# A change to a kernel

A Trainium2 kernel in raw Bass. Each change is traced through the code before it is run; then its result is given, and at the end why.

## The inputs

From the reference program:

~~~python
D_MODEL = 1024
BATCH = 1
SEQ = 256
DEPTH = 1
GRID_W = 64
CTX_LEN = 256
ATT_HEADS = 16
ATT_KV_HEADS = 4
ATT_HEAD_DIM = 64
ATT_GROUP = ATT_HEADS // ATT_KV_HEADS
WINDOW = 128
ATT_BLOCK = 128
ROPE_BASE = 10000.0
ATT_SCALE = ATT_HEAD_DIM ** -0.5
ML_HEADS = 4
ML_QK_DIM = 128
ML_V_DIM = 256
ML_CHUNK = 128
D_FF = 2816
CONV_W = 3
EPS = 1e-6
NEG_INF = -1e30
ATT_Q_W = ATT_HEADS * ATT_HEAD_DIM
ATT_KV_W = ATT_KV_HEADS * ATT_HEAD_DIM
ML_QK_W = ML_HEADS * ML_QK_DIM
ML_V_W = ML_HEADS * ML_V_DIM
ML_GATE_W = 2 * 2 * ML_HEADS
IN_SPLITS = (ATT_Q_W, ATT_KV_W, ATT_KV_W, ML_QK_W, ML_QK_W, ML_V_W, ML_V_W, ML_GATE_W, D_MODEL, D_MODEL)
IN_W = ATT_Q_W + 2 * ATT_KV_W + 2 * ML_QK_W + 2 * ML_V_W + ML_GATE_W + 2 * D_MODEL
DEPTH_2 = 2
HEAD_DIM = 64
H_FOX = 8
H_SB = 8
N_HEADS = H_FOX + H_SB
MIX_WIDTH = N_HEADS * HEAD_DIM
ATTN_IN = 3 * MIX_WIDTH + H_FOX
CONV_WIDTH = D_MODEL
CONV_K = 3
FFN_CONV_K = 3
Q_BLOCK = 128
N_ATTN = (DEPTH_2 + 1) // 2
def setup_inputs(seed=0):
    out = dict(first_inputs(seed))
    for name, value in second_inputs(seed + 1).items():
        if name != "x":
            out[name + "_2"] = value
    return out
def setup_inputs(seed=0):
    import zlib
    import numpy as np
    out = dict(_drawn_inputs(seed))
    spreads = {}
    factors = {'norm1_w': 8.0,
     'q_norm_w': 8.0,
     'k_norm_w': 8.0,
     'attn_sink': 8.0,
     'ml_norm_w': 25.28,
     'norm2_w': 7.335,
     'conv_b': 7.72,
     'attn_norm_2': 2.929,
     'fox_q_gain_2': 23.746,
     'fox_k_gain_2': 8.0,
     'sb_q_gain_2': 39.201,
     'sb_k_gain_2': 35.077,
     'conv_norm_2': 8.0,
     'ffn_norm_2': 8.0}
    for name, (base, spread) in spreads.items():
        noise = np.random.default_rng([zlib.crc32(name.encode()), seed]).standard_normal(out[name].shape)
        drawn = base * np.exp(spread * noise) if base else spread * noise
        out[name] = jnp.asarray(drawn.astype(out[name].dtype))
    for name, factor in factors.items():
        out[name] = (out[name] * factor).astype(out[name].dtype)
    return out
~~~

## The kernel

This version passes the check below. Parts that the changes do not touch are left out, as marked.

~~~python
import concourse.bass as bass
from concourse import mybir
from contextlib import ExitStack
import numpy as np
P = 128
D = 1024
KC = D // P
T = 256
HD = 64
FF = 2816
NF = FF // P
RING = 6
NEG = -1e30
EPS = 1e-6
W_IN_JOBS = (["mk"] * 4 + ["mq"] * 4 + ["mv"] * 4 + ["ak"] * 2 + ["mv"] * 4 + ["av"] * 2 + ["aq"] * 8 + ["mo"] * 8
# ... lines 16 to 24 left out
MOD_FIRST = 2 * KC
GM0 = W_IN_JOBS.index("gm")
STREAM = [("mod", n) for n in range(MOD_FIRST)] + [("w", s) for s in range(GM0)]
# ... lines 28 to 47 left out
C_IDENT, C_ONES, C_MASKA, C_SELQ = 0, 128, 256, 384
C_KEEP = 512
# ... lines 50 to 62 left out
A_KT, A_QT, A_V, A_AK, A_AV, A_AQ, A_MO, A_WORK = 0, 2048, 3072, 7168, 8192, 9216, 11264, 13312
A_END = A_WORK + 3584
GATE_P = 100
def build(nc, xc_d, crow_d, params_d, const_d, const1_d, const2_d, wgate_d, wf_d, stream_d, out_d):
# ... lines 67 to 69 left out
    with ctx:
# ... lines 71 to 77 left out
        X = sb("X", [P, KC, 2 * T])
        Hh = sb("Hh", [P, KC, 2 * T], f32r)
        Hl = sb("Hl", [P, KC, 2 * T], f32r)
# ... lines 81 to 83 left out
        K0 = sb("k0", [P, C_KEEP])
        KX = sb("kx", [P, C1_N])
        PR = sb("params", [P, N_PARAMS])
# ... lines 87 to 90 left out
        ROWS = sb("rows", [P, 768])
        NG = sb("ng", [P, 2, T])
        PS = ctx.enter_context(nc.psum_tensor("ps", [P, 8, 512], f32))
        ident = K0[:, C_IDENT:C_IDENT + P]
        ones = K0[:, C_ONES:C_ONES + P]
        maskA = K0[:, C_MASKA:C_MASKA + P]
        def pr(name, a=0, b=None, rows=slice(None)):
            lo, hi = PC[name]
            return PR[rows, lo + a:(hi if b is None else lo + b)]
        def ar(at, n, rows=slice(None)):
            return AR[rows, at:at + n]
# ... lines 102 to 107 left out
        moT = ar(A_MO, 2048).rearrange("p (b t) -> p b t", b=8)
        gaT = ar(A_V, 2048).rearrange("p (b t) -> p b t", b=8)
        gmT = ar(A_V + 2048, 2048).rearrange("p (b t) -> p b t", b=8)
        attN = ar(A_KT, 2048).rearrange("p (q n) -> p q n", q=2)
        mlN = X[:, :, T:2 * T]
        sq = ar(A_V, 4096).rearrange("p (k t) -> p k t", k=KC)
        work = ar(A_WORK, 3584)
# ... lines 115 to 158 left out
        S = {n: sem(n) for n in (
            "silu_c", "mod_acc", "sq_ready", "y0_done", "hh_done", "wg_hi", "evac_a", "gate_act", "em_done", "qk_sq",
            "row_act", "ctx_exp", "lat_exp", "ml_sq", "ml_act", "att_exp", "sink_act", "sig_done", "t_hi",
            "down_hi", "centre", "silu_done", "f_act", "sb_l", "sb_w", "fox_exp", "t2_hi", "cu_c", "mix_t",
            "x_ready", "newton", "h32_done", "hl_done", "small", "mod_ready", "evac_v", "gate_add", "gate_lf",
            "rows_ready", "em_arg", "ut_ready", "row_v", "rq_done", "arg_done", "pmul_done", "comb_done",
# ... lines 165 to 174 left out
        def _(sp):
            def load(r, m=None):
                if r >= RING:
                    kind, n = STREAM[r - RING]
# ... lines 179 to 186 left out
                src = stream_d[r] if m is None else stream_d[bass.ds(r + RING * m, 1)].rearrange("a p n -> p (a n)")
                sp.dma_start(raw[:, r % RING, :], src).then_inc(raw_in[r % RING], 16)
# ... lines 189 to 206 left out
        def _(pool):
            pool.dma_start(crow, crow_d).then_inc(s_crow, 16)
            pool.dma_start(K0[:, :], const_d).then_inc(s_k0, 16)
            pool.dma_start(PR[:, :], params_d).then_inc(s_par, 16)
            pool.dma_start(KX[:, :], const1_d).then_inc(s_kx, 16)
            pool.dma_start(ar(A_KT, KC * GATE_P), wgate_d).then_inc(s_wg, 16)
            def rest(s, m=None):
                pool.wait_ge(hi_done, s + 1 if m is None else s + 1 + RING * m)
                slot, rslot = s % RING, RAW_OF_W[s] % RING
                pool.tensor_tensor(wlo[:, slot, :], raw[:, rslot, :], whi[:, slot, :].bitcast(f32),
                                   ALU.subtract).then_inc(rest_done[0], 1)
# ... lines 218 to 225 left out
            while s < S_END:
# ... lines 227 to 233 left out
                else:
                    if s == S_ATT2:
# ... lines 236 to 238 left out
                        pool.dma_start(ar(A_MO, KC * 8), wf_d).then_inc(s_wf, 16)
# ... lines 240 to 244 left out
        for q, kind in enumerate(W_IN_JOBS):
            if kind in ("mv", "av"):
                gp_bank.append(None)
                gp_before.append(None)
                if W_IN_JOBS[q + 1] != kind:
                    share = 2 if kind == "mv" else 1
                    _n = {"a": _n["a"] + share, "v": _n["v"] + share}
            else:
                gp_bank.append(len(_own) % 2)
                gp_before.append(_own[-2] if len(_own) >= 2 else None)
                _own.append(q)
                who = "v" if kind in ("ak", "aq") else "a"
                _n = {**_n, who: _n[who] + 1}
# ... lines 258 to 264 stand in the diff
        def splittable(q, made=MOD_FIRST):
            t = q
            while t + 1 < S_END and t < q + RING:
                if any(kind == "mod" and n >= made for kind, n in STREAM[:RAW_OF_W[t + 1] - RING + 1]):
# ... lines 269 to 271 left out
        def unit(u):
            b, half, qt = u // 4, (u // 2) % 2, u % 2
            return b, half, qt, 16 * qt + 2 * b + half
# ... lines 275 to 279 left out
        def p_lat(h):
            return work[:, 768 * (h % 2):768 * (h % 2) + 768]
        def p_ctx(h):
            return work[:, 1536 + 1024 * (h % 2):2560 + 1024 * (h % 2)].rearrange("p (d n) -> p d n", d=2)
# ... lines 284 to 289 stand in the diff
        gg = lf
        q2 = ar(0, 4096).rearrange("p (b t) -> p b t", b=16)
        v2 = ar(4096, 2048).rearrange("p (t n) -> p t n", t=2)
        o2 = ar(6144, 2048).rearrange("p (q n) -> p q n", q=2)
        sbL = [ar(8192 + 384 * i, 384) for i in range(2)]
        sbS = [ar(8960 + 384 * i, 384) for i in range(2)]
        sbB = [ar(9728 + 384 * i, 384) for i in range(2)]
        sbW = [ar(10496 + 384 * i, 384) for i in range(2)]
        wf_raw = ar(A_MO, KC * 8)
        wfh = sb("wfh", [P, KC, 8], f32r)
        wfl = sb("wfl", [P, KC, 8], f32r)
        sqr2 = [ar(11392 + 256 * i, 256) for i in range(2)]
        fr = [ar(11904 + 256 * i, 256) for i in range(5)]
# ... lines 303 to 308 stand in the diff
        def fin_bank(i):
            return (6 if i < 8 else 0) + i % 2
        FFP = {S_FFN1: ("cw0", 0), S_FFN2: ("cw1", 1), S_FFN3: ("cw2", 2)}
        @block.tensor
        def _(pe):
            def mm3(out, lh, ll, rh, rl, start, stop):
                pe.matmul(out, lh, rh, start=start, stop=False, skip_group_check=True)
                pe.matmul(out, lh, rl, start=False, stop=False, skip_group_check=True)
                return pe.matmul(out, ll, rh, start=False, stop=stop, skip_group_check=True)
            def w(s, k):
                return whi[:, s % RING, k * P:(k + 1) * P], wlo[:, s % RING, k * P:(k + 1) * P]
            def product_t(s, out, c0, n, norm=None):
                for k in range(KC):
                    if norm is not None:
                        pe.wait_ge(S["hl_done"], HU[norm] + (2 * k + 2 if norm == 0 else k + 1))
                    mm = mm3(out, *w(s, k), Hh[:, k, c0:c0 + n], Hl[:, k, c0:c0 + n], k == 0, k == KC - 1)
                mm.then_inc(blk_done, 1)
            def product_n(s, width, k0, at, norm=None):
                for c in range(D // width):
# ... lines 328 to 331 left out
                    for half in range(width // wide):
                        cols = slice(width * c + wide * half, width * c + wide * half + wide)
                        wh_, wl_ = whi[:, s % RING, cols], wlo[:, s % RING, cols]
                        for tt, (out, first) in at(half):
                            tok = slice(tt * P, tt * P + P)
                            pe.matmul(out, Hh[:, k, tok], wh_, start=k == 0 and first, stop=False,
                                      skip_group_check=True)
                            pe.matmul(out, Hl[:, k, tok], wh_, start=False, stop=False, skip_group_check=True)
                            mm = pe.matmul(out, Hh[:, k, tok], wl_, start=False, stop=k == KC - 1,
                                           skip_group_check=True)
                mm.then_inc(blk_done, 1)
            def product_k(s, rh, rl, first, last):
                for n in range(KC):
                    mm = mm3(PS[:, n // 2, (n % 2) * T:(n % 2) * T + T], *w(s, n), rh, rl,
                             first and n % 2 == 0, last)
                mm.then_inc(blk_done, 1)
            def sumsq(n):
                width, bank = (2 * T, 1) if n == 0 else (T, 4)
                for k in range(KC):
                    pe.wait_ge(S["sq_ready"], 8 * n + k + 1)
                    mm = pe.matmul(PS[:, bank, 0:width], ones, sq[:, k, 0:width], start=k == 0, stop=k == KC - 1)
                mm.then_inc(S["ss_ready"], 1)
# ... lines 354 to 360 left out
            for k in range(KC):
                pe.wait_ge(S["hl_done"], 2 * k + 2)
                mm = mm3(PS[0:GATE_P, 2, :], wgh[:, k, :], wgl[:, k, :], Hh[:, k, :], Hl[:, k, :],
                         k == 0, k == KC - 1)
            mm.then_inc(S["gates_ps"], 1)
            def gp_job(q):
                kind, bank = W_IN_JOBS[q], gp_bank[q]
                if gp_before[q] is not None:
                    before = gp_before[q]
                    if W_IN_JOBS[before] in ("ak", "aq"):
                        pe.wait_ge(S["evac_v"], gp_after[before]["v"])
                    else:
                        pe.wait_ge(S["evac_a"], gp_after[before]["a"])
                wait_rest(pe, q)
                if kind == "mv":
                    i = q - (MV_A - 3 if q <= MV_A else MV_B - 3)
                    if q == MV_A - 3:
                        pe.wait_ge(S["silu_c"], 4)
                    if q == MV_B - 3:
                        wait_evacuated(pe, MV_A)
                    product_n(q, 512, 2 * i, lambda half: [(tt, (PS[:, 4 + tt, :], True)) for tt in range(4)])
                elif kind == "av":
                    if q == AV:
                        pe.wait_ge(S["ut_ready"], 1)
                    product_n(q, 256, 4 * (q - AV), lambda half: [
                        (tt, (PS[:, 2 + tt // 2, T * (tt % 2):T * (tt % 2) + T], tt % 2 == 0)) for tt in range(4)])
                else:
                    n = 2 * T if kind in ("mk", "ak") else T
                    product_t(q, PS[:, bank, 0:n], 0, n)
            def key_query_sums(i):
                pe.wait_ge(S["qk_sq"], i + 1)
                if i < 2:
                    mm = pe.matmul(PS[0:4, 7, :], K0[:, C_SELQ + 16 * i:C_SELQ + 16 * i + 4], sqr[i % 2],
                                   start=i == 0, stop=i == 1)
                else:
                    b = i - 2
                    mm = pe.matmul(PS[0:16, 6, 0:T], K0[:, C_SELQ + 16 * b:C_SELQ + 16 * b + 16],
                                   sqr[i % 2][:, 0:T], start=b == 0, stop=b == 7)
                mm.then_inc(S["st_done"], 1)
            pe.wait_ge(s_kx, 16)
            for q in range(28):
                gp_job(q)
                if q == 10:
# ... lines 404 to 407 left out
                    for tt in range(2):
                        mm = pe.transpose(PS[:, 3, 144 + 36 * tt:180 + 36 * tt], NG[0:36, 1, P * tt:P * tt + P],
                                          ident[0:36, 0:36])
                    mm.then_inc(S["u_t"], 1)
# ... lines 412 to 417 left out
            def decay_rows(h):
# ... lines 419 to 423 left out
                for d in range(2):
                    r = 32 * d + h
                    mm = pe.matmul(PS[:, 4, T * d:T * d + T], ident[0:36, r:r + 1].broadcast_to((36, P)),
                                   NG[0:36, 0, :], start=True, stop=True)
                mm.then_inc(S["bc_done"], 1)
            def ml_scores(h):
                if h >= 1:
                    pe.wait_ge(S["pmul_done"], 6 * h)
                for st in range(4):
                    mm = pe.matmul(PS[:, 2 + st // 2, T * (st % 2):T * (st % 2) + T], kT[:, h, P * st:P * st + P],
                                   qT[:, h, :], start=True, stop=True)
                mm.then_inc(S["qk_done"], 1)
            def ml_values(h):
# ... lines 437 to 439 left out
                for d in range(2):
                    for tt in range(2):
# ... lines 442 to 447 left out
                        for i, (st, prob) in enumerate(parts):
                            a, z = i == 0, i == len(parts) - 1
                            pe.matmul(PS[:, 5 + d, T * tt:T * tt + T], prob, mV[:, st, T * h:T * h + T],
                                      start=a, stop=z)
                            mm = pe.matmul(PS[:, 7, 2 * d + tt:2 * d + tt + 1], prob, ones[:, 0:1], start=a, stop=z)
                mm.then_inc(S["pv_done"], 1)
            pe.wait_ge(S["rq_done"], 2)
            wait_evacuated(pe, MO - 1)
            for h in range(5):
                if h < 4:
                    decay_rows(h)
                    ml_scores(h)
                    gp_job(28 + 2 * h)
                if h >= 1:
                    ml_values(h - 1)
                if h < 4:
                    gp_job(29 + 2 * h)
            pe.wait_ge(S["comb_done"], 28)
            pe.wait_ge(S["c_kept"], 2)
# ... lines 467 to 472 stand in the diff
                else:
                    pe.wait_ge(S["spread_ready"], 1)
                if i < 2:
                    src, rows, sel, n = akT[:, i, :], ROWS[0:4, 256:768], spread[0:4, P * i:P * i + P], 2 * T
                else:
                    b = i - 2
                    src, rows, sel, n = aqT[:, b, :], ROWS[0:16, 0:256], spread[0:16, P * b:P * b + P], T
                pe.matmul(PS[:, 2 + i % 2, 0:T], KX[:, C1_ROT:C1_ROT + P], src[:, 0:T], start=True, stop=True)
# ... lines 481 to 487 stand in the diff
                    pe.wait_ge(S["qk_fin"], 10)
                else:
                    pe.wait_ge(S["att_exp"], u - 1)
                rows = slice(HD * half, HD * half + HD)
                bank = 2 + u % 2
                pe.matmul(PS[:, bank, :], aqT[rows, b, P * qt:P * qt + P], akT[rows, b // 4, :],
                          start=True, stop=False, skip_group_check=True)
                cols, mask = (slice(P, 2 * P), maskA) if qt == 0 else (slice(0, P), KX[:, C1_MASKB:C1_MASKB + P])
                pe.matmul(PS[:, bank, cols], ident, mask, start=False, stop=True,
                          skip_group_check=True).then_inc(S["sc_done"], 1)
            def att_transposes(u):
                pe.wait_ge(S["att_exp"], u + 1)
                if u >= 2:
                    pe.wait_ge(S["pt_done"], u - 1)
                for kt in range(4):
                    mm = pe.transpose(PS[:, 4 + u % 2, P * kt:P * kt + P], a_P[u % 3][:, P * kt:P * kt + P], ident)
                mm.then_inc(S["tr_done"], 1)
            def att_values(u):
                b, half, qt, _ = unit(u)
# ... lines 507 to 513 stand in the diff
                kv = 2 * (b // 4) + half
                for kt in range(4):
                    mm = pe.matmul(PS[:, 6 + g % 2, at:at + HD], a_PT[u % 2][:, P * kt:P * kt + P],
                                   avN[:, kt, HD * kv:HD * kv + HD], start=kt == 0, stop=kt == 3)
                mm.then_inc(S["av_done"], 1)
            for u in range(34):
                if u < 32:
                    att_scores(u)
                    if u % 4 == 0:
                        gp_job(GM0 + u // 4)
                if 1 <= u < 33:
                    att_transposes(u - 1)
# ... lines 526 to 545 stand in the diff
                wait_rest(pe, s)
                pe.wait_ge(S["down_lo"], i + 1)
                product_k(s, dh[:, i % 2, :], dl[:, i % 2, :], i == 0, i == KC - 1)
            pe.wait_ge(S["t_lo"], 2 * KC)
# ... lines 550 to 559 left out
            def ffn(f, norm):
                nf = FFN_STARTS.index(f)
# ... lines 562 to 612 left out
            for j in range(16):
# ... lines 614 to 617 left out
                if j == 1:
                    pe.wait_ge(S["wg_lo"], 2)
                    for k in range(KC):
                        mm = mm3(PS[0:8, 7, 0:T], wfh[:, k, :], wfl[:, k, :], Hh[:, k, 0:T], Hl[:, k, 0:T],
                                 k == 0, k == KC - 1)
                    mm.then_inc(S["gates2_ps"], 1)
# ... lines 624 to 630 left out
            def sb_scores(h):
                rows, b = half_of(h)
# ... lines 633 to 640 left out
            def sb_later(h):
# ... lines 642 to 644 left out
                bank = 4 + h % 2
                pe.matmul(PS[:, bank, 0:T], tri, sbS[h % 2][:, 0:T], start=True, stop=False, skip_group_check=True)
                pe.matmul(PS[:, bank, P:T], ones, sbS[h % 2][:, T:T + P], start=False, stop=True,
                          skip_group_check=True)
                pe.matmul(PS[:, bank, T:T + P], tri, sbS[h % 2][:, T:T + P], start=False, stop=True,
                          skip_group_check=True).then_inc(S["r_done"], 1)
            def sb_values(h):
                pe.wait_ge(S["sb_wm"], h + 1)
                v = slice(512 + HD * h, 512 + HD * h + HD)
                at = slice(HD * h, HD * h + HD)
                pe.matmul(PS[:, 6, at], sbW[h % 2][:, 0:P], v2[:, 0, v], start=True, stop=True)
                pe.matmul(PS[:, 7, at], sbW[h % 2][:, P:T], v2[:, 0, v], start=True, stop=False)
                pe.matmul(PS[:, 7, at], sbW[h % 2][:, T:T + P], v2[:, 1, v], start=False,
# ... lines 658 to 667 left out
                    sb_values(h - 2)
            def fox_scores(u):
                h, qt = u // 2, u % 2
                n = P * (qt + 1)
# ... lines 672 to 691 stand in the diff
                    pe.wait_ge(S["fox_pt"], u - 1)
                else:
                    pe.wait_ge(S["sb_arg"], 8)
                for kt in range(u % 2 + 1):
                    mm = pe.transpose(PS[:, 4 + u % 2, P * kt:P * kt + P], f_P[u % 3][:, P * kt:P * kt + P], ident)
                mm.then_inc(S["ft_done"], 1)
            def fox_values(u):
                h, qt = u // 2, u % 2
# ... lines 700 to 702 left out
                for kt in range(qt + 1):
                    mm = pe.matmul(PS[:, 6 + qt, HD * h:HD * h + HD], f_PT[u % 2][:, P * kt:P * kt + P],
                                   v2[:, kt, HD * h:HD * h + HD], start=kt == 0, stop=kt == qt)
                mm.then_inc(S["fv_done"], 1)
# ... lines 707 to 713 left out
            for i in (4, 5, 6, 7, 0, 1, 2, 3):
# ... lines 715 to 722 left out
                for tt in range(2):
                    mm = pe.transpose(PS[:, 4 + n % 2, P * tt:P * tt + P], o2[:, tt, P * i:P * i + P], ident)
                mm.then_inc(S["t2_ps"], 1)
# ... lines 726 to 751 left out
        def _(act):
            nxt = [0]
            def split_hi(s, m=None):
# ... lines 755 to 762 left out
                act.activation(whi[:, s % RING, :], raw[:, r % RING, :], ACT.Copy).then_inc(hi_done, 1)
# ... lines 764 to 768 left out
            for n in range(4):
                act.wait_ge(S["c_bc"], n + 1)
                act.activation(ar(A_MO + 512 * n, 512), PS[:, 4 + n, :], ACT.Silu).then_inc(S["silu_c"], 1)
# ... lines 772 to 783 left out
            def rsqrt_start(n):
                width, bank = (2 * T, 1) if n == 0 else (T, 4)
# ... lines 786 to 790 left out
            def norm_hi(n, u, shift=None):
# ... lines 792 to 794 left out
                if shift is None:
                    act.activation(out, h32[:, u % 4, :], ACT.Copy).then_inc(S["hh_done"], 1)
# ... lines 797 to 824 left out
            def evac(q, made=MOD_FIRST):
                kind, bank = W_IN_JOBS[q], gp_bank[q]
                if kind != "mv" or q in (MV_A, MV_B):
                    act.wait_ge(blk_done, q + 1)
                if kind == "mk":
                    if q == 0:
                        act.wait_ge(S["wg_lo"], 1)
                    act.activation(kT[:, q, :], PS[:, bank, :], ACT.Copy, scale=float(P) ** -0.5)\
                       .then_inc(S["evac_a"], 1)
                elif kind == "mq":
                    act.activation(qT[:, q - 4, :], PS[:, bank, 0:T], ACT.Copy).then_inc(S["evac_a"], 1)
                elif kind == "mv" and q in (MV_A, MV_B):
                    for tt in range(2):
                        at = 0 if q == MV_A else 512
                        act.activation(mV[:, tt, at:at + 512], PS[:, 4 + tt, :], ACT.Copy).then_inc(S["evac_a"], 1)
                elif kind == "av" and q > AV:
                    act.activation(avN[:, 0:2, :].rearrange("p t n -> p (t n)"), PS[:, 2, :], ACT.Copy)\
                       .then_inc(S["evac_a"], 1)
                elif kind in ("mo", "ga", "gm"):
# ... lines 844 to 850 stand in the diff
                    if i >= 2:
                        act.wait_ge(S["st_done"], i - 1)
                    else:
                        act.wait_ge(S["ut_ready"], 1)
                    act.activation(sqr[i % 2][:, 0:n], PS[:, bank, 0:n], ACT.Square).then_inc(S["qk_sq"], 1)
                splits_upto(splittable(q, made))
            for q in range(28):
                evac(q)
# ... lines 859 to 861 left out
            for i, (rows, bank, n) in enumerate(((4, 7, 2 * T), (16, 6, T))):
                y = work[0:rows, 1024 + 512 * i:1024 + 512 * i + n]
                act.wait_ge(S["st_done"], 2 if i == 0 else 10)
                act.activation(y, PS[0:rows, bank, 0:n], ACT.Ln, bias=epsc[0:rows], scale=1.0 / HD)\
# ... lines 866 to 869 left out
            for h in range(5):
                if h < 4:
                    if h >= 2:
                        act.wait_ge(S["pv_done"], h - 1)
# ... lines 874 to 879 left out
                    evac(28 + 2 * h)
                    act.activation(p_lat(h), p_lat(h), ACT.Exp).then_inc(S["lat_exp"], 1)
                if h >= 1:
                    act.wait_ge(S["comb_done"], 7 * h)
                    for tt in range(2):
                        if h > 1 or tt > 0:
                            act.wait_ge(S["ml_sq"], 2 * (h - 1) + tt)
                        act.activation(ROWJ[:, :], mlN[:, 4 * tt + h - 1, :], ACT.Square,
                                       accum_out=mss[:, 4 * tt + h - 1:4 * tt + h]).then_inc(S["ml_sq"], 1)
                if h < 4:
                    evac(29 + 2 * h)
            act.wait_ge(S["ml_sq"], 8)
# ... lines 892 to 901 stand in the diff
                if u >= 3:
                    act.wait_ge(S["tr_done"], u - 2)
                act.activation(a_P[u % 3], PS[:, 2 + u % 2, :], ACT.Exp, bias=nmx[:, col:col + 1],
                               accum_out=rsum[:, col:col + 1]).then_inc(S["att_exp"], 1)
                if u % 4 == 1:
                    evac(GM0 + u // 4, MOD_FIRST + u)
# ... lines 908 to 922 stand in the diff
                    act.wait_ge(blk_done, S_BRANCH + 3 * (i - 2) + 5)
                act.activation(dh[:, i % 2, :], work[:, 1536 + 256 * (i % 2):1792 + 256 * (i % 2)], ACT.Copy)\
                   .then_inc(S["down_hi"], 1)
                splits_upto(S_BRANCH + 3 * i + 1 + RING)
            splits_upto(S_FFN1 + 4)
            def norm(n, shift=None):
                act.preload_act_table_set("natural_log_exp_and_others")
# ... lines 930 to 933 left out
            def ffn(f):
                nf, base = FFN_STARTS.index(f), DOWN[f]
                act.preload_act_table_set("silu_and_others")
                splits_upto(f + 5)
                def step(i, m=None):
# ... lines 939 to 963 left out
                    act.activation(dh[:, slot, :], TC[slot][1 - gate], ACT.Copy).then_inc(S["down_hi"], 1)
# ... lines 965 to 977 left out
            act.activation(wfh[:, :, :].rearrange("p k n -> p (k n)"), wf_raw, ACT.Copy).then_inc(S["wg_hi"], 1)
# ... lines 979 to 987 left out
            for j in range(16):
# ... lines 989 to 992 left out
                if j == 4:
                    act.wait_ge(S["f_add"], 1)
                    act.activation(fr[1][0:8, :], fr[0][0:8, :], ACT.Abs).then_inc(S["f_act"], 1)
                    act.wait_ge(S["f_act"], 1)
                    act.activation(fr[1][0:8, :], fr[1][0:8, :], ACT.Exp, scale=-1.0).then_inc(S["f_act"], 1)
                    act.wait_ge(S["f_act"], 2)
                    act.activation(fr[1][0:8, :], fr[1][0:8, :], ACT.Ln, bias=1.0).then_inc(S["f_act"], 1)
# ... lines 1000 to 1022 left out
            for u in range(16):
                h, qt = u // 2, u % 2
# ... lines 1025 to 1030 left out
            for n in range(8):
                i = (n + 4) % 8
                act.wait_ge(S["t2_ps"], n + 1)
                act.activation(Hh[:, i, 0:T], PS[:, 4 + n % 2, 0:T], ACT.Copy).then_inc(S["t2_hi"], 1)
# ... lines 1035 to 1040 left out
            for i in range(KC):
# ... lines 1042 to 1045 left out
                act.activation(mixC[i % 2], PS[:, 4 + (3 * i) % 4, 0:T], ACT.Copy).then_inc(S["cu_c"], 1)
# ... lines 1047 to 1056 left out
                act.activation(dh[:, i % 2, :], mixT[i % 2], ACT.Copy).then_inc(S["down_hi"], 1)
# ... lines 1058 to 1062 left out
        def _(dve):
            chain = [0]
            def link(ins):
                chain[0] += 1
                ins.then_inc(S["v_chain"], 1)
                dve.wait_ge(S["v_chain"], chain[0])
# ... lines 1069 to 1102 left out
            def norm(n, scale, shift=None):
                width, bank = (2 * T, 1) if n == 0 else (T, 4)
# ... lines 1105 to 1114 left out
                for u in range(units + 1):
# ... lines 1116 to 1126 left out
                    if u >= 1:
                        w_ = u - 1
                        k, v = chunk(w_)
                        dve.wait_ge(S["hh_done"], HU[n] + w_ + 1)
# ... lines 1131 to 1134 left out
                        else:
                            dve.scalar_tensor_tensor(Hl[:, k, v * T:v * T + T], h32[:, w_ % 4, :], shift(w_), hi,
                                                     ALU.add, ALU.subtract).then_inc(S["hl_done"], 1)
# ... lines 1138 to 1159 left out
            dve.tensor_tensor(uu[0:36], gt[0:36], b0[0:36], ALU.subtract).then_inc(S["rows_ready"], 1)
# ... lines 1161 to 1164 left out
            dve.tensor_tensor(NG[0:36, 1, :], NG[0:36, 0, :], b0[0:36, 0:T], ALU.subtract).then_inc(S["em_arg"], 1)
            def evac(q):
                kind, bank = W_IN_JOBS[q], gp_bank[q]
                if kind == "mv" and q in (MV_A, MV_B):
                    dve.wait_ge(blk_done, q + 1)
                    for tt in range(2, 4):
                        at = 0 if q == MV_A else 512
                        dve.tensor_copy(mV[:, tt, at:at + 512], PS[:, 4 + tt, :]).then_inc(S["evac_v"], 1)
                elif kind == "av" and q > AV:
                    dve.wait_ge(blk_done, q + 1)
                    dve.tensor_copy(avN[:, 2:4, :].rearrange("p t n -> p (t n)"), PS[:, 3, :])\
                       .then_inc(S["evac_v"], 1)
                elif kind == "ak":
                    dve.wait_ge(S["qk_sq"], q - AK + 1)
                    dve.tensor_scalar(akT[:, q - AK, :], PS[:, bank, :], pr("kn"), None, ALU.mult)\
                       .then_inc(S["evac_v"], 1)
                elif kind == "aq":
                    dve.wait_ge(S["qk_sq"], q - AQ + 3)
                    dve.tensor_scalar(aqT[:, q - AQ, :], PS[:, bank, 0:T], qgain, None, ALU.mult)\
                       .then_inc(S["evac_v"], 1)
# ... lines 1185 to 1200 left out
            def combine(h):
                dve.wait_ge(S["pv_done"], h + 1)
# ... lines 1203 to 1213 left out
                for tt in range(2):
                    dve.wait_ge(S["comb_done"], 7 * h + 4 + tt)
# ... lines 1216 to 1218 left out
            for h in range(5):
                if h < 4:
                    dve.wait_ge(S["bc_done"], h + 1)
                    if h >= 2:
                        dve.wait_ge(S["pv_done"], h - 1)
# ... lines 1224 to 1236 left out
                    for (d, st, t0, width, mask), at in zip(LAT, LAT_AT):
                        dve.tensor_tensor(p_lat(h)[:, at:at + width], p_lat(h)[:, at:at + width],
# ... lines 1239 to 1243 left out
            newton(ms_v, ms_y, ms_t, ms_r, mss, 1.0 / T, S["ml_norm"], lambda x: dve.wait_ge(S["ml_act"], x))
            dve.wait_ge(S["ml_norm"], 1)
            for g in range(4):
                dve.tensor_tensor(mlN[:, 2 * g:2 * g + 2, :], mlN[:, 2 * g:2 * g + 2, :],
                                  ms_r[:, 2 * g:2 * g + 2].unsqueeze(2).broadcast_to((P, 2, T)), ALU.mult)\
                   .then_inc(S["ml_norm"], 1)
            def make_spread(blocks):
                n = 2 * blocks
                dve.tensor_copy(spread[0:n, 0:P * blocks].rearrange("r (h d) -> r h d", d=HD),
                                ident[0:n, 0:n].unsqueeze(2).broadcast_to((n, n, HD))).then_inc(S["spread_ready"], 1)
            make_spread(8)
# ... lines 1255 to 1260 stand in the diff
                dve.wait_ge(S["rot_done"], i + 1)
                dve.tensor_tensor(rt[0], x[:, 0:T], cos, ALU.mult)
                link(dve.tensor_tensor(rt[1], PS[:, 2 + i % 2, 0:T], sin, ALU.mult))
                link(dve.tensor_tensor(rt[0], rt[0], rt[1], ALU.add))
                if i < 2:
# ... lines 1266 to 1271 stand in the diff
                    _, _, _, col = unit(u)
                    dve.wait_ge(S["sc_done"], u + 1)
                    dve.tensor_reduce(nmx[:, col:col + 1], PS[:, 2 + u % 2, :], AX.X, ALU.max, negate=True)\
                       .then_inc(S["att_max"], 1)
# ... lines 1276 to 1282 left out
                if 1 <= u < 33:
                    w_ = u - 1
                    dve.wait_ge(S["tr_done"], w_ + 1)
                    if w_ >= 2:
                        dve.wait_ge(S["av_done"], w_ - 1)
                    dve.tensor_copy(a_PT[w_ % 2], PS[:, 4 + w_ % 2, :]).then_inc(S["pt_done"], 1)
                if u >= 10 and (u - 2) % 8 == 0 or u == 33:
                    g = (u - 2) // 8 - 1 if u < 33 else 3
                    dve.wait_ge(S["av_done"], 8 * g + 8)
                    dve.tensor_copy(attN[:, :, 256 * g:256 * g + 256],
                                    PS[:, 6 + g % 2, :].rearrange("p (q n) -> p q n", q=2)).then_inc(S["pv_out"], 1)
            dve.wait_ge(mod_done, mod_ops(6 * KC - 1))
            link(dve.tensor_tensor(MODB[:, :], MODB[:, :], pr("b_mod", 16, 48), ALU.add))
            dve.wait_ge(S["att_max"], 64)
            dve.wait_ge(S["att_exp"], 32)
            dve.tensor_tensor(esk, nmx, pr("sink"), ALU.add).then_inc(S["sink_add"], 1)
            dve.wait_ge(S["sink_act"], 1)
            link(dve.tensor_tensor(rsum, rsum, esk, ALU.add))
            link(dve.reciprocal(rinv, rsum))
            dve.wait_ge(S["pv_out"], 4)
# ... lines 1303 to 1327 stand in the diff
                t = work[:, 2048 + 256 * (i % 2):2304 + 256 * (i % 2)]
                dve.wait_ge(blk_done, S_BRANCH + (0 if i == 0 else 3 * i - 1) + 2)
                dve.tensor_tensor(y, pa, gaT[:, i, :], ALU.mult).then_inc(S["mix_y"], 1)
                dve.tensor_tensor(t, pm, gmT[:, i, :], ALU.mult).then_inc(S["mix_y"], 1)
# ... lines 1332 to 1334 left out
                dve.tensor_tensor(dl[:, i % 2, :], y, dh[:, i % 2, :].bitcast(f32), ALU.subtract)\
                   .then_inc(S["down_lo"], 1)
            dve.scalar_tensor_tensor(sc2, MODB[:, 16:24], 1.0, pr("norm2"), ALU.add, ALU.mult)\
# ... lines 1338 to 1348 left out
            def ffn(f):
# ... lines 1350 to 1354 left out
                def copy_taps(i, m=None):
                    lo = PC[cw][0] + 8 * i
                    src = PR[:, lo:lo + 8] if m is None else PR[:, bass.ds(lo + 16 * m, 8)]
                    dve.tensor_copy(cwb[:, i % 2, :], src).then_inc(S["cw_copy"], 1)
                def rest(s, m=None):
                    dve.wait_ge(hi_done, s + 1 if m is None else s + 1 + RING * m)
                    dve.tensor_tensor(wlo[:, s % RING, :], raw[:, RAW_OF_W[s] % RING, :],
                                      whi[:, s % RING, :].bitcast(f32), ALU.subtract).then_inc(rest_done[1], 1)
# ... lines 1363 to 1423 left out
            for bank in range(4):
                dve.tensor_copy(v2[:, bank // 2, 512 * (bank % 2):512 * (bank % 2) + 512], PS[:, bank, :])\
                   .then_inc(S["evac_v"], 1)
            for j in range(16):
                dve.wait_ge(S["qk_sq"], 10 + j + 1)
                dve.tensor_copy(q2[:, j, :], PS[:, 4 + j % 2, 0:T]).then_inc(S["evac_v"], 1)
                if j == 3:
                    dve.wait_ge(S["gates2_ps"], 1)
                    dve.tensor_scalar(fr[0][0:8, :], PS[0:8, 7, 0:T], pr("fb", rows=slice(0, 8)), None, ALU.add)\
                       .then_inc(S["f_add"], 1)
                if j == 5:
                    dve.wait_ge(S["f_act"], 3)
                    link(dve.scalar_tensor_tensor(fr[2][0:8, :], fr[0][0:8, :], 0.0, fr[1][0:8, :],
                                                  ALU.min, ALU.subtract))
                    link(dve.memset(fr[0], 1.0))
                    dve.tensor_tensor_scan(fr[3][0:8, :], fr[0][0:8, :], fr[2][0:8, :], 0.0, ALU.mult, ALU.add)\
# ... lines 1440 to 1445 stand in the diff
                    finish_qk(j - 8)
            row_rstd(3)
            for h in range(10):
                if h < 8:
# ... lines 1450 to 1456 left out
                    dve.scalar_tensor_tensor(lb, z, 0.0, L, ALU.min, ALU.subtract).then_inc(S["sb_sp"], 1)
# ... lines 1458 to 1473 left out
            for qt in range(2):
                dve.tensor_copy(o2[:, qt, 512:1024], PS[:, 6 + qt, :]).then_inc(S["sb_out"], 1)
            for u in range(17):
                if u < 16:
                    h, qt = u // 2, u % 2
                    col = 8 * qt + h
                    dve.wait_ge(S["fs_done"], u + 1)
                    dve.tensor_reduce(foxnm[:, col:col + 1], PS[:, 2 + u % 2, 0:P * (qt + 1)], AX.X, ALU.max,
                                      negate=True).then_inc(S["fox_max"], 1)
                if u >= 1:
                    w_ = u - 1
                    dve.wait_ge(S["ft_done"], w_ + 1)
                    if w_ >= 2:
                        dve.wait_ge(S["fv_done"], w_ - 1)
                    n = P * (w_ % 2 + 1)
                    dve.tensor_copy(f_PT[w_ % 2][:, 0:n], PS[:, 4 + w_ % 2, 0:n]).then_inc(S["fox_pt"], 1)
# ... lines 1490 to 1538 left out
    per = D // width
# ... lines 1540 to 1555 left out
def layout(inp):
    w_mod = inp["w_mod"][0]
    w_in = inp["w_in"][0]
    at = np.cumsum([0, 1024, 256, 256, 512, 512, 1024, 1024, 16, 1024, 1024])
    aq, ak, av, mq, mk, mv, mo, mg, ga, gm = (int(a) for a in at[:10])
# ... lines 1561 to 1571 left out
    rows = np.concatenate([np.arange(HD * h, HD * h + HD) for h in order])
# ... lines 1573 to 1612 left out
    for name, src in (("qn", "q_norm_w"), ("kn", "k_norm_w"), ("foxq", "fox_q_gain_2"), ("foxk", "fox_k_gain_2"),
                      ("sbq", "sb_q_gain_2"), ("sbk", "sb_k_gain_2")):
# ... lines 1615 to 1676 left out
~~~

## The check

Each version is built for the chip and then run in the instruction-level simulator with its race detector on. The run must end, and the outputs must be finite and agree with the reference within bounds. A version can fail by a data race, a semaphore race, a deadlock, NaN or inf, wrong values, a read of memory that it has not written, or a refusal by the build. The simulator fills memory that was never written with NaN and refuses most reads of bytes that still belong to an earlier tile.

## Change 1, to the kernel above

~~~diff
--- before.py
+++ after.py
@@ -258,7 +258,7 @@
             gp_after.append(_n)
         MV_A, MV_B = (q for q in range(1, GM0) if W_IN_JOBS[q] == "mv" != W_IN_JOBS[q + 1])
         AV = W_IN_JOBS.index("av")
-        AK, AQ, MO = (W_IN_JOBS.index(kind) for kind in ("ak", "aq", "mo"))
+        AK, AQ, MO, GA = (W_IN_JOBS.index(kind) for kind in ("ak", "aq", "mo", "ga"))
         def wait_evacuated(eng, q):
             eng.wait_ge(S["evac_a"], gp_after[q]["a"])
             eng.wait_ge(S["evac_v"], gp_after[q]["v"])
@@ -284,6 +284,7 @@
         a_P = [work[:, 512 * i:512 * i + 512] for i in range(3)]
         a_PT = [work[:, 1536 + 512 * i:2048 + 512 * i] for i in range(2)]
         rt = [work[:, 2560:2816], work[:, 2816:3072]]
+        ml32 = [work[:, 1536 + 256 * i:1792 + 256 * i] for i in range(3)]
         spread = work[:, 0:1024]
         sqr = [work[:, 0:512], work[:, 512:1024]]
         gt, gl, lf, bb, on, b0, uu = (work[:, 512 * i:512 * i + 512] for i in range(7))
@@ -303,6 +304,8 @@
         rr2 = [work[:, 2048 + 256 * i:2304 + 256 * i] for i in range(6)]
         f_P = [work[:, 256 * i:256 * i + 256] for i in range(3)]
         f_PT = [work[:, 768 + 256 * i:1024 + 256 * i] for i in range(2)]
+        cfk, cfq, selr = Hh[0:40, 3, T:2 * T], Hh[0:40, 4, T:2 * T], Hh[0:40, 5, T:T + 8]
+        identr, maskr = Hh[:, 0, T:T + P], [Hh[:, 1, T:2 * T], Hh[:, 2, T:2 * T]]
         foxnm, foxsum, foxinv = SM[:, 292:308], SM[:, 308:324], SM[:, 324:340]
         tri = KX[:, C2_TRI:C2_TRI + 128]
         strict = KX[:, C2_MS:C2_MS + 384]
@@ -467,6 +470,16 @@
             for half in range(2):
                 pe.matmul(PS[:, 6 + half, :], ones[64:65, :], c_kept[half], start=True, stop=True)\
                   .then_inc(S["c_bc"], 1)
+            def ml_transposes(i):
+                pe.wait_ge(S["ml_norm"], 5)
+                if i >= 2:
+                    pe.wait_ge(S["ml_m32"], i - 1)
+                else:
+                    pe.wait_ge(S["c_moved"], 2)
+                for tt in range(2):
+                    mm = pe.transpose(PS[:, 6 + i % 2, P * tt:P * tt + P],
+                                      mlN[:, 4 * tt + i // 2, P * (i % 2):P * (i % 2) + P], ident)
+                mm.then_inc(S["t_ps"], 1)
             for i in range(10):
                 if i >= 2:
                     pe.wait_ge(S["qk_fin"], i - 1)
@@ -481,7 +494,8 @@
                 pe.matmul(PS[:, 4 + i % 2, 0:n], sel, rows,
                           start=True, stop=True).then_inc(S["rot_done"], 1)
                 if i >= 2:
-                    gp_job(36 + i - 2)
+                    gp_job(GA + i - 2)
+                    ml_transposes(i - 2)
             def att_scores(u):
                 b, half, qt, col = unit(u)
                 if u < 4:
@@ -507,7 +521,7 @@
                 pe.wait_ge(S["pt_done"], u + 1)
                 g = u // 8
                 if u == 0:
-                    pe.wait_ge(S["c_moved"], 2)
+                    pe.wait_ge(S["ml_m32"], 8)
                 if g >= 2 and u % 8 == 0:
                     pe.wait_ge(S["pv_out"], g - 1)
                 at = 256 * qt + HD * ((2 * b + half) % 4)
@@ -526,20 +540,14 @@
                 if u >= 2:
                     att_values(u - 2)
             wait_evacuated(pe, S_BRANCH - 1)
-            for i in range(KC):
-                pe.wait_ge(S["ml_norm"], 5)
-                if i >= 2:
-                    pe.wait_ge(S["ml_m32"], i - 1)
-                for tt in range(2):
-                    mm = pe.transpose(PS[:, 2 + i % 2, P * tt:P * tt + P],
-                                      mlN[:, 4 * tt + i // 2, P * (i % 2):P * (i % 2) + P], ident)
-                mm.then_inc(S["t_ps"], 1)
+            pe.wait_ge(S["pt_done"], 32)
             for i in range(KC):
                 pe.wait_ge(S["att_norm"], 1)
-                if i >= 2:
-                    pe.wait_ge(S["t_lo"], KC + i - 1)
+                if i >= 4:
+                    pe.wait_ge(S["t_lo"], KC + i - 3)
                 for tt in range(2):
-                    mm = pe.transpose(PS[:, i % 2, P * tt:P * tt + P], attN[:, tt, P * i:P * i + P], ident)
+                    mm = pe.transpose(PS[:, (0, 1, 4, 5)[i % 4], P * tt:P * tt + P], attN[:, tt, P * i:P * i + P],
+                                      ident)
                 mm.then_inc(S["t_ps"], 1)
             def branch_down(i):
                 s = S_BRANCH + (3 * i + 4 if i < KC - 1 else 3 * KC - 1)
@@ -672,20 +680,17 @@
                 rows, b = half_of(h)
                 if u < 2:
                     pe.wait_ge(S["sb_sp"], 16)
-                    pe.wait_ge(S["cf_ready"], 2)
+                    pe.wait_ge(S["cf_ready"], 3)
                     pe.wait_ge(S["qk_fin"], 26)
                 else:
                     pe.wait_ge(S["fox_exp"], u - 1)
-                out = PS[:, 2 + u % 2, 0:n]
-                pe.matmul(out, q2[rows, 8 + b, P * qt:P * qt + P], q2[rows, 12 + b, 0:n], start=True, stop=False,
+                out, sel = PS[:, 2 + u % 2, 0:T], selr[:, h:h + 1]
+                pe.matmul(out, sel.broadcast_to((40, P)), cfk, start=True, stop=False, skip_group_check=True)
+                pe.matmul(out, cfq[:, P * qt:P * qt + P], sel.broadcast_to((40, T)), start=False, stop=False,
                           skip_group_check=True)
-                sel = ident[0:8, h:h + 1]
-                pe.matmul(out, sel.broadcast_to((8, P)), fr[4][0:8, 0:n], start=False, stop=False,
-                          skip_group_check=True)
-                pe.matmul(out, fr[3][0:8, P * qt:P * qt + P], sel.broadcast_to((8, n)), start=False, stop=False,
-                          skip_group_check=True)
-                pe.matmul(PS[:, 2 + u % 2, P * qt:P * qt + P], ident, maskA, start=False, stop=True,
-                          skip_group_check=True).then_inc(S["fs_done"], 1)
+                pe.matmul(out, identr, maskr[qt], start=False, stop=False, skip_group_check=True)
+                pe.matmul(PS[:, 2 + u % 2, 0:n], q2[rows, 8 + b, P * qt:P * qt + P], q2[rows, 12 + b, 0:n],
+                          start=False, stop=True, skip_group_check=True).then_inc(S["fs_done"], 1)
             def fox_transposes(u):
                 pe.wait_ge(S["fox_exp"], u + 1)
                 if u >= 2:
@@ -844,7 +849,8 @@
                     if q == MO:
                         act.wait_ge(S["c_kept"], 2)
                     dst = {"mo": moT, "ga": gaT, "gm": gmT}[kind][:, (q - MO) % KC, :]
-                    act.activation(dst, PS[:, bank, 0:T], ACT.Copy).then_inc(S["evac_a"], 1)
+                    act.activation(dst, PS[:, bank, 0:T], ACT.Sigmoid if kind == "ga" else ACT.Copy)\
+                       .then_inc(S["evac_a"], 1)
                 elif kind in ("ak", "aq"):
                     i = q - AK if kind == "ak" else q - AQ + 2
                     n = 2 * T if kind == "ak" else T
@@ -892,10 +898,14 @@
             act.activation(ms_y, mss, ACT.Ln, bias=epsc, scale=1.0 / T).then_inc(S["ml_act"], 1)
             act.wait_ge(S["ml_act"], 1)
             act.activation(ms_y, ms_y, ACT.Exp, scale=-0.5).then_inc(S["ml_act"], 1)
-            for q in range(36, 44):
-                if q == 36:
-                    act.wait_ge(S["pv_done"], 4)
-                evac(q)
+            act.preload_act_table_set("sigmoid_and_others")
+            act.activation(ar(A_MO, 2048), ar(A_MO, 2048), ACT.Sigmoid).then_inc(S["sig_done"], 1)
+            act.wait_ge(S["pv_done"], 4)
+            for i in range(KC):
+                evac(GA + i)
+                act.wait_ge(S["ml_m32"], i + 1)
+                act.activation(Hh[:, i, T:2 * T], ml32[i % 3], ACT.Copy).then_inc(S["t_hi"], 1)
+            act.preload_act_table_set("natural_log_exp_and_others")
             for u in range(32):
                 _, _, _, col = unit(u)
                 act.wait_ge(S["att_max"], 2 * u + 2)
@@ -908,15 +918,11 @@
             act.wait_ge(S["sink_add"], 1)
             act.activation(esk, esk, ACT.Exp).then_inc(S["sink_act"], 1)
             splits_upto(S_BRANCH + RING - 1)
-            act.preload_act_table_set("sigmoid_and_others")
-            for at in (A_MO, A_V, A_V + 2048):
-                act.activation(ar(at, 2048), ar(at, 2048), ACT.Sigmoid).then_inc(S["sig_done"], 1)
-            for i in range(KC):
-                act.wait_ge(S["ml_m32"], i + 1)
-                act.activation(Hh[:, i, T:2 * T], a_P[i % 3][:, 0:T], ACT.Copy).then_inc(S["t_hi"], 1)
             for i in range(KC):
                 act.wait_ge(S["t_ps"], KC + i + 1)
-                act.activation(Hh[:, i, 0:T], PS[:, i % 2, 0:T], ACT.Copy).then_inc(S["t_hi"], 1)
+                act.activation(Hh[:, i, 0:T], PS[:, (0, 1, 4, 5)[i % 4], 0:T], ACT.Copy).then_inc(S["t_hi"], 1)
+            act.preload_act_table_set("sigmoid_and_others")
+            act.activation(ar(A_V + 2048, 2048), ar(A_V + 2048, 2048), ACT.Sigmoid).then_inc(S["sig_done"], 1)
             for i in range(KC):
                 act.wait_ge(S["mix_y"], 3 * i + 3)
                 if i >= 2:
@@ -1255,6 +1261,19 @@
             for half in range(2):
                 dve.wait_ge(S["c_bc"], 5 + half)
                 dve.tensor_copy(c_lat[:, 512 * half:512 * half + 512], PS[:, 6 + half, :]).then_inc(S["c_moved"], 1)
+            def ml_operand(j):
+                if j < KC:
+                    dve.wait_ge(S["sig_done"], 1)
+                    dve.wait_ge(S["t_ps"], j + 1)
+                    if j >= 3:
+                        dve.wait_ge(S["t_lo"], j - 2)
+                    dve.scalar_tensor_tensor(ml32[j % 3], PS[:, 6 + j % 2, 0:T], pr("mlnorm", j, j + 1),
+                                             moT[:, j, :], ALU.mult, ALU.mult).then_inc(S["ml_m32"], 1)
+                if j >= 1:
+                    w_ = j - 1
+                    dve.wait_ge(S["t_hi"], w_ + 1)
+                    dve.tensor_tensor(Hl[:, w_, T:2 * T], ml32[w_ % 3], Hh[:, w_, T:2 * T].bitcast(f32),
+                                      ALU.subtract).then_inc(S["t_lo"], 1)
             cos, sin = KX[:, C1_COS:C1_COS + T], KX[:, C1_SIN:C1_SIN + T]
             for i in range(10):
                 x = akT[:, i, :] if i < 2 else aqT[:, i - 2, :]
@@ -1266,6 +1285,10 @@
                     link(dve.tensor_tensor(x[:, T:2 * T], x[:, T:2 * T], PS[:, 4 + i % 2, T:2 * T], ALU.mult))
                 dve.tensor_tensor(x[:, 0:T], rt[0], PS[:, 4 + i % 2, 0:T], ALU.mult).then_inc(S["qk_fin"], 1)
                 dve.wait_ge(S["qk_fin"], i + 1)
+                if i >= 3:
+                    ml_operand(i - 3)
+            for j in (7, 8):
+                ml_operand(j)
             dve.wait_ge(S["c_moved"], 2)
             for u in range(34):
                 if u < 32:
@@ -1303,25 +1326,11 @@
             attH = ar(A_KT, 2048).rearrange("p (h d) -> p h d", d=HD)
             dve.tensor_tensor(attH, attH, rinv.unsqueeze(2).broadcast_to((P, 32, HD)), ALU.mult)\
                .then_inc(S["att_norm"], 1)
-            dve.wait_ge(S["sig_done"], 1)
-            for i in range(KC + 1):
-                if i < KC:
-                    dve.wait_ge(S["t_ps"], i + 1)
-                    if i >= 3:
-                        dve.wait_ge(S["t_lo"], i - 2)
-                    dve.scalar_tensor_tensor(a_P[i % 3][:, 0:T], PS[:, 2 + i % 2, 0:T],
-                                             pr("mlnorm", i, i + 1), moT[:, i, :], ALU.mult, ALU.mult)\
-                       .then_inc(S["ml_m32"], 1)
-                if i >= 1:
-                    w_ = i - 1
-                    dve.wait_ge(S["t_hi"], w_ + 1)
-                    dve.tensor_tensor(Hl[:, w_, T:2 * T], a_P[w_ % 3][:, 0:T], Hh[:, w_, T:2 * T].bitcast(f32),
-                                      ALU.subtract).then_inc(S["t_lo"], 1)
             for i in range(KC):
                 dve.wait_ge(S["t_hi"], KC + i + 1)
-                dve.tensor_tensor(Hl[:, i, 0:T], PS[:, i % 2, 0:T], Hh[:, i, 0:T].bitcast(f32), ALU.subtract)\
-                   .then_inc(S["t_lo"], 1)
-            dve.wait_ge(S["sig_done"], 3)
+                dve.tensor_tensor(Hl[:, i, 0:T], PS[:, (0, 1, 4, 5)[i % 4], 0:T], Hh[:, i, 0:T].bitcast(f32),
+                                  ALU.subtract).then_inc(S["t_lo"], 1)
+            dve.wait_ge(S["sig_done"], 2)
             for i in range(KC):
                 pa, pm = (PS[:, 4 + 2 * (i % 2) + j, 0:T] for j in range(2))
                 y = work[:, 1536 + 256 * (i % 2):1792 + 256 * (i % 2)]
@@ -1440,6 +1449,20 @@
                        .then_inc(S["cf_ready"], 1)
                     dve.wait_ge(S["cf_ready"], 1)
                     dve.tensor_scalar(fr[4][0:8, :], fr[3][0:8, :], -1.0, None, ALU.mult).then_inc(S["cf_ready"], 1)
+                    dve.wait_ge(S["cf_ready"], 2)
+                    for rows_r, src in ((cfk, fr[4]), (cfq, fr[3])):
+                        link(dve.tensor_scalar(rows_r, K0[0:40, 0:T], 0.0, None, ALU.mult))
+                        link(dve.tensor_copy(rows_r[0:8, :], src[0:8, :]))
+                        link(dve.tensor_tensor(rows_r[32:40, :], src[0:8, :], rows_r[0:8, :].bitcast(f32),
+                                               ALU.subtract))
+                    link(dve.tensor_scalar(selr, K0[0:40, 0:8], 0.0, None, ALU.mult))
+                    link(dve.tensor_copy(selr[0:8, :], ident[0:8, 0:8]))
+                    link(dve.tensor_copy(selr[32:40, :], ident[32:40, 32:40]))
+                    link(dve.tensor_copy(identr, ident))
+                    for qt in range(2):
+                        link(dve.tensor_scalar(maskr[qt], K0[:, 0:T], 0.0, None, ALU.mult))
+                        link(dve.tensor_copy(maskr[qt][:, P * qt:P * qt + P], maskA))
+                    dve.memset(fr[0], 1.0).then_inc(S["cf_ready"], 1)
                 if j in (6, 10, 14):
                     row_rstd((j - 6) // 4)
                 if j >= 8:
~~~

### Trace

1. The diff, in order.
 - `GA` is the first "ga" job. The counts 4+4+4+2+4+2+8+8 give 36.
 - `ml32` is three 256-column tiles at work 1536, 1792 and 2048.
 - `cfk`, `cfq`, `selr`, `identr` and `maskr` are views of `Hh[:, 0..5, T:2T]`.
 - PE: `ml_transposes` moves into the ten-trip rotation loop, banks 6/7. `att_values(0)` waits `ml_m32` 8. The attN transposes take banks 0, 1, 4, 5 after `pt_done` 32.
 - PE: fox scores now use f32r operands, full width T, q2 product last, `cf_ready` 3.
 - ACT: ga is evacuated with Sigmoid; mo's sigmoid and the ml high halves come before attention; gm's sigmoid comes after.
 - DVE: `ml_operand` sits in the rotation loop, the old loop is removed, `sig_done` waits become 1 and 2, and fox operands are built at j == 5.

2. Can the interleaved loop deadlock? PE trip i=2 runs rotation 2, `gp_job(36)`, then `ml_transposes(0)`, which waits `ml_norm` 5 (newton 1 plus four multiplies) and `c_moved` 2. DVE issues both before its own loop. DVE trip 3 waits `rot_done` 4, issued by PE at the start of trip 3, then runs `ml_operand(0)`: `t_ps` 1 came from PE trip 2. ACT runs `evac(36)`, waits `ml_m32` 1, and writes Hh chunk 0, giving `t_hi` 1.

3. Middle, PE trip 6: it waits `qk_fin` 5, which DVE trip 4 gives after `ml_operand(0)` of trip 3. `gp_job(40)` waits for job 38's evacuation. ACT reaches `evac(38)` after `ml_m32` 2, which DVE trip 4 gives from `rot_done` 5. `ml_transposes(4)` waits `ml_m32` 3, DVE trip 5, needing `rot_done` 6 from PE trip 5. DVE's `ml_operand(3)` waits `t_lo` 1, given in `ml_operand(1)`, and `t_hi` 3, which ACT gives after `evac(38)`. Every wait points backwards.

4. Last: PE trip 9 runs `gp_job(43)` and `ml_transposes(7)` (`ml_m32` 6, DVE trip 8). DVE calls j=7 and j=8 after its loop; j=7 gives `ml_m32` 8, ACT gives `t_hi` 8, j=8 gives `t_lo` 8. ACT blocks here on nothing that attention gives. No cycle.

5. Are banks 6/7 free? The c broadcasts follow `comb_done` 28, and DVE's copies of them give `c_moved` 2. Transpose i reuses bank 6+i%2 after `ml_m32` i-1, which covers read i-2. `att_values(0)` waits `ml_m32` 8, covering both banks. Rotations hold 2 to 5, gp jobs 0 and 1. No reader and writer of one bank are left unordered.

6. Does `ml32` (1536:2304) meet live data? p_ctx is read by PE up to `pv_done` 4, and DVE's `combine(3)` waited it. `spread` ends at 1024 and `rt` starts at 2560. Slot j%3 is rewritten after `t_lo` j-2, and that low half came after ACT's `t_hi` for the same tile. a_PT[0] covers 1536:2048; DVE writes it after `ml_operand(8)` waited `t_hi` 8, with its reductions in between on the FIFO queue, and after `tr_done` 1, which follows those reductions. Closed.

7. Do early writes of `Hh[:, i, T:2T]` hit readers? The 2T-wide jobs are mk, ak, mv and av, all before job 20. ACT waits `blk_done` 37 in `evac(36)`. `Hl` is written after `t_hi`. Jobs aq, mo, ga and gm read 0:T only. The branch products wait `t_lo` 16.

8. Is mo's in-place Sigmoid a same-engine read-after-write hole? `evac(35)` is followed by the last squares, `act.wait_ge(S["ml_sq"], 8)` and `ml_act` 1. The Trainium skill's PSUM page calls ScalarE's queue strict FIFO; the Vector page warns that same-engine reads of fresh data need a semaphore. The waited increments come from later ACT instructions, so the copies have finished. gaT lies over mV: `pv_done` 4 precedes `evac(36)`. Its destination index is (36-28)%8 = 0. gm's last copy is followed by `att_max`, `sink_add` and `t_ps` waits on later work before its Sigmoid. DVE reads moT after `sig_done` 1, and gaT and gmT after 2; the total of increments is 2.

9. attN transposes: banks 0/1 are covered by `wait_evacuated(pe, S_BRANCH - 1)`, banks 4/5 by `pt_done` 32. Trip 4 reuses bank 0 after `t_lo` 9, which is low half 0; trip 7 waits 12 for low half 3. ACT and DVE use the same tuple. `t_ps` 9..16, `t_hi` 9..16 and `t_lo` 9..16 keep one producer each. Branch outputs in 4..7 follow `t_lo` 16. Overwriting `Hh[:, i, 0:T]` follows `t_ps`, behind every gm product on PE.

10. Tables: sigmoid set for mo and ga, natural_log_exp for attention, sigmoid again for gm. Copy, used by the weight splits, is in every set.

11. Fox operands. Who writes all 40 rows before PE reads? `tensor_scalar(rows_r, K0[0:40, 0:T], 0.0)` zeroes 0..39 from identity and ones, both finite. Rows 0:8 get the rounded value, rows 32:40 the remainder. Both inputs of that subtraction start at partition 0; the output starts at 32, a quadrant start. `selr` has identity at 0:8 and, from `ident[32:40, 32:40]`, at 32:40. Each step is linked, and the memset gives `cf_ready` 3. That memset rewrites fr[0] with the 1.0 it already held, after the scan (`cf_ready` 1).

12. Does the arithmetic agree? The first matmul gives out[q,k] = hi+lo of -c[k]. The second gives c[q]. `identr` times `maskr[qt]` adds maskA at columns P*qt..P*qt+P, as before. The last adds q·k over 0:n. For qt=0 columns 128:256 are written and never read (`0:P * (qt + 1)`). For qt=1 n is 256. start=True covers 0:T in the bank, so the bits are set everywhere before the accumulates. The hi and lo split keeps the gates precise; 1.0 is exact and a rounded -1e30 still masks.

13. Legality: each f32r matmul has both operands f32r, written by DVE as such. The zero-step `sel` was used before in f32; whether f32r bars a zero step, the Trainium skill does not say. A full-height matmul stands between the 40-row ones and the rows 64:128 q2 product, so row tiles do not adjoin.

14. Is `Hh[..., T:2T]` free in the second layer? Printed accesses there (`Hh[:, k, 0:T]`, `Hh[:, i, 0:T]`) use 0:T. Norm widths are T for n > 0. The ffn lines and some aliases are left out. The branch reads that end its first-layer use precede this by a whole FFN.

15. Forecast: no printed access is left unordered, and no wait lacks its increment. The riskiest new accesses are `ml32` under a_PT, closed by `t_hi` 8 in `ml_operand(8)` and by `tr_done` 1, and the fox operands in f32r, closed by `cf_ready` 3. The remaining doubt is a builder rule on f32r broadcasts or an unseen user of Hh's upper half. A pass is expected.

Verdict before the run: it passes the check (chance of passing: 80 in 100).

### Result

The version failed with a data race.

~~~text
PsumBankConflict: PSUM bank conflict (core 0): PE WRITE(ps) and the earlier PE WRITE(ps) both use PSUM bank 2, partitions 0-31, and nothing orders them: the earlier instruction is PE instruction #4645 and engine PE is only synchronized with PE instructions through #4638. PSUM collision: two Tensor Engine matmuls from different row tiles (stationary operands at SBUF partitions 0 and 64, tiling mode 64x128) write the same PSUM bank quadrant (partitions 0-127 and 0-127) without ordering. The PE array runs different row tiles of one tiling mode concurrently; on trn2 this is NRT error 1004 (PSUM_COLLISION) at 4 or more fp32 columns per matmul and silently wrong sums at 1-2 columns.
Prior Instruction I-5093 :  PE Matmult out=[dt.float32@ps_set+1024:[[4096, 128], [1, 256]]] in=[dt.float32r@Hh_set+2817:[[4096, 40], [0, 256]], dt.float32r@Hh_set+2304:[[4096, 40], [1, 128]]] start_tensor_calc=False stop_tensor_calc=False tile_size=(64, 128) tile_position=(0, 0) 
Current Instruction I-5095 :  PE Matmult out=[dt.float32@ps_set+1024:[[4096, 128], [1, 128]]] in=[dt.float32@arena_set+1084416:[[16896, 64], [1, 128]], dt.float32@arena_set+1083392:[[16896, 64], [1, 128]]] start_tensor_calc=False stop_tensor_calc=True tile_size=(64, 128) tile_position=(64, 0)  update:S[fs_done]++1
~~~

## Why change 1 failed

Another version passed the same check. Against the failing version:

~~~diff
--- before.py
+++ after.py
@@ -304,7 +304,7 @@
         rr2 = [work[:, 2048 + 256 * i:2304 + 256 * i] for i in range(6)]
         f_P = [work[:, 256 * i:256 * i + 256] for i in range(3)]
         f_PT = [work[:, 768 + 256 * i:1024 + 256 * i] for i in range(2)]
-        cfk, cfq, selr = Hh[0:40, 3, T:2 * T], Hh[0:40, 4, T:2 * T], Hh[0:40, 5, T:T + 8]
+        cfk, cfq, selr = Hh[:, 3, T:2 * T], Hh[:, 4, T:2 * T], Hh[:, 5, T:T + 8]
         identr, maskr = Hh[:, 0, T:T + P], [Hh[:, 1, T:2 * T], Hh[:, 2, T:2 * T]]
         foxnm, foxsum, foxinv = SM[:, 292:308], SM[:, 308:324], SM[:, 324:340]
         tri = KX[:, C2_TRI:C2_TRI + 128]
@@ -685,8 +685,8 @@
                 else:
                     pe.wait_ge(S["fox_exp"], u - 1)
                 out, sel = PS[:, 2 + u % 2, 0:T], selr[:, h:h + 1]
-                pe.matmul(out, sel.broadcast_to((40, P)), cfk, start=True, stop=False, skip_group_check=True)
-                pe.matmul(out, cfq[:, P * qt:P * qt + P], sel.broadcast_to((40, T)), start=False, stop=False,
+                pe.matmul(out, sel.broadcast_to((P, P)), cfk, start=True, stop=False, skip_group_check=True)
+                pe.matmul(out, cfq[:, P * qt:P * qt + P], sel.broadcast_to((P, T)), start=False, stop=False,
                           skip_group_check=True)
                 pe.matmul(out, identr, maskr[qt], start=False, stop=False, skip_group_check=True)
                 pe.matmul(PS[:, 2 + u % 2, 0:n], q2[rows, 8 + b, P * qt:P * qt + P], q2[rows, 12 + b, 0:n],
@@ -1451,11 +1451,11 @@
                     dve.tensor_scalar(fr[4][0:8, :], fr[3][0:8, :], -1.0, None, ALU.mult).then_inc(S["cf_ready"], 1)
                     dve.wait_ge(S["cf_ready"], 2)
                     for rows_r, src in ((cfk, fr[4]), (cfq, fr[3])):
-                        link(dve.tensor_scalar(rows_r, K0[0:40, 0:T], 0.0, None, ALU.mult))
+                        link(dve.tensor_scalar(rows_r, K0[:, 0:T], 0.0, None, ALU.mult))
                         link(dve.tensor_copy(rows_r[0:8, :], src[0:8, :]))
                         link(dve.tensor_tensor(rows_r[32:40, :], src[0:8, :], rows_r[0:8, :].bitcast(f32),
                                                ALU.subtract))
-                    link(dve.tensor_scalar(selr, K0[0:40, 0:8], 0.0, None, ALU.mult))
+                    link(dve.tensor_scalar(selr, K0[:, 0:8], 0.0, None, ALU.mult))
                     link(dve.tensor_copy(selr[0:8, :], ident[0:8, 0:8]))
                     link(dve.tensor_copy(selr[32:40, :], ident[32:40, 32:40]))
                     link(dve.tensor_copy(identr, ident))
~~~

The fault is in `fox_scores`. `cfk`, `cfq` and `selr` span 40 partitions, and the message gives the `cfq` matmul I-5093 `tile_size=(64, 128) tile_position=(0, 0)`. The q2 matmul I-5095 contracts 64 rows at `tile_position=(64, 0)`, in the same mode.

The operands name the trip. Hh offset 2304 is 4·512+256, so `cfq` with qt=0. Offset 2817 is 5·512+256+1, so `selr` column h=1. Hence u=2, bank 2, with `rows` on the upper half. No semaphore separates the two writes, and the `identr` matmul between them, 128 rows tall, does not count as order for the checker. At h=0 both matmuls sit in row tile 0.

In the old kernel `sel` had 8 rows. That likely gave a 32-row mode, so no two row tiles of one mode met; its tile size is not printed.

The repair widens the views and both broadcasts to 128 rows and zeroes rows 40 to 127 through `K0[:, 0:T]` and, for `selr`, `K0[:, 0:8]`. The sums stay the same and only q2 uses a partial row tile in the bank, so the pair is gone: a cure.

The deciding rule is in the message and in the Trainium skill's PSUM page: different row tiles of one mode writing one bank quadrant collide, measured as error 1004 at four or more columns. Whether the intervening full-height matmul would separate them on a chip is not settled there; not run.

The trace in hindsight. Step 13 went wrong: "A full-height matmul stands between the 40-row ones and the rows 64:128 q2 product, so row tiles do not adjoin." It found the right pair, then closed it by assuming that a full-height matmul orders the two. No cited rule says so. The PSUM page asks for synchronisation between different row tiles in one bank, and none of the four matmuls waits on anything after the first.

The printed code showed the new condition. The contraction grew from `ident[0:8, h:h + 1]` to `Hh[0:40, ...]`, which passes 32 rows and so needs a 64-row tile. That is the height of the q2 operand, whose odd heads start at partition 64. Step 12 treated the four matmuls as arithmetic in one bank and never gave them tile positions. Step 15 carried the error on with "no printed access is left unordered", and its list of remaining doubts left the row-tile pair out.

Step 13's other doubt, a zero step on an f32r operand, was no fault: the passing version still broadcasts `sel`. The recounted waits in steps 2 to 4 and 9 hold.

To carry over. When a change alters the partition count or start of a matmul operand, write down each matmul's row tile and tiling mode for every head parity. Two row tiles of one mode in one PSUM bank quadrant need real synchronisation, and this checker does not accept a full-height matmul between them as such.
